# A change to a kernel

A Trainium2 kernel in raw Bass for eight cores. Each change is traced through the code before it is run; then its result is given, and at the end why.

## The inputs

From the reference program:

~~~python
D_MODEL = 1024
BATCH = 8
SEQ = 2048
DEPTH = 2
PLE_DIM = 256
HEAD_DIM = 64
DA_HEADS = 4
DA_V = 2 * HEAD_DIM
DA_QK = DA_HEADS * 2 * HEAD_DIM
DA_WIDTH = DA_HEADS * DA_V
MLA_HEADS = 8
MLA_NOPE = 64
MLA_ROPE = 32
MLA_V = 64
MLA_Q_RANK = 256
MLA_KV_RANK = 128
MLA_WIDTH = MLA_HEADS * MLA_V
SW_HEADS = 8
SW_KV_HEADS = 2
SW_GROUP = SW_HEADS // SW_KV_HEADS
SW_WINDOW = 128
SW_WIDTH = SW_HEADS * HEAD_DIM
N_BRANCHES = 3
REL_BUCKETS = 32
REL_MAX_DIST = 128
BIAS_HEADS = DA_HEADS + SW_HEADS
Q_BLOCK = 128
ROPE_THETA = 10000.0
EPS = 1e-6
NEG = -1e30
IN_SIZES = (DA_QK, DA_QK, DA_WIDTH, DA_WIDTH,
            MLA_Q_RANK, MLA_KV_RANK, MLA_ROPE, MLA_WIDTH,
            SW_HEADS * HEAD_DIM, SW_KV_HEADS * HEAD_DIM, SW_KV_HEADS * HEAD_DIM, SW_WIDTH,
            N_BRANCHES * D_MODEL)
IN_TOTAL = sum(IN_SIZES)
def setup_inputs(seed: int = 0) -> dict:
    key = jax.random.key(seed)
    ks = jax.random.split(key, 24)
    f32 = jnp.float32
    def nrm(k, shape, scale):
        return jax.random.normal(k, shape, f32) * scale
    def gain(k, shape):
        return 1.0 + 0.05 * jax.random.normal(k, shape, f32)
    start = jax.random.randint(ks[2], (BATCH, 1), 0, 4096, dtype=jnp.int32)
    positions = start + jnp.arange(SEQ, dtype=jnp.int32)[None, :]
    return {
        "x": nrm(ks[0], (BATCH, SEQ, D_MODEL), 1.0),
        "p": nrm(ks[1], (DEPTH, BATCH, SEQ, PLE_DIM), 1.0),
        "positions": positions,
        "rel_bias": nrm(ks[3], (REL_BUCKETS, BIAS_HEADS), 0.3),
        "norm_pre": gain(ks[4], (DEPTH, D_MODEL)),
        "norm_post": gain(ks[5], (DEPTH, D_MODEL)),
        "w_in": nrm(ks[6], (DEPTH, D_MODEL, IN_TOTAL), D_MODEL ** -0.5),
        "da_lambda": nrm(ks[7], (DEPTH, 4, HEAD_DIM), 0.1),
        "da_subln": gain(ks[8], (DEPTH, DA_V)),
        "mla_q_norm": gain(ks[9], (DEPTH, MLA_Q_RANK)),
        "mla_w_qb": nrm(ks[10], (DEPTH, MLA_Q_RANK, MLA_HEADS * (MLA_NOPE + MLA_ROPE)), MLA_Q_RANK ** -0.5),
        "mla_kv_norm": gain(ks[11], (DEPTH, MLA_KV_RANK)),
        "mla_w_kvb": nrm(ks[12], (DEPTH, MLA_KV_RANK, MLA_HEADS * (MLA_NOPE + MLA_V)), MLA_KV_RANK ** -0.5),
        "sw_sinks": nrm(ks[13], (DEPTH, SW_HEADS), 0.5),
        "w_br_a": nrm(ks[14], (DEPTH, DA_WIDTH, D_MODEL), DA_WIDTH ** -0.5),
        "w_br_b": nrm(ks[15], (DEPTH, MLA_WIDTH, D_MODEL), MLA_WIDTH ** -0.5),
        "w_br_c": nrm(ks[16], (DEPTH, SW_WIDTH, D_MODEL), SW_WIDTH ** -0.5),
        "w_out": nrm(ks[17], (DEPTH, D_MODEL, D_MODEL), D_MODEL ** -0.5),
        "w_ple_gate": nrm(ks[18], (DEPTH, D_MODEL, D_MODEL), D_MODEL ** -0.5),
        "w_ple_proj": nrm(ks[19], (DEPTH, PLE_DIM, D_MODEL), PLE_DIM ** -0.5),
    }
~~~

## The kernel

This version passes the check below. Parts that the changes do not touch are left out, as marked.

~~~python
import math
import numpy as np
import ml_dtypes
import concourse.bass as bass
import concourse.mybir as mybir
from concourse.ap import AP
from concourse.bass_utils import run_bass_kernel_spmd
F32 = mybir.dt.float32
BF16 = mybir.dt.bfloat16
I32 = mybir.dt.int32
U8 = mybir.dt.uint8
AF = mybir.ActivationFunctionType
ALU = mybir.AluOpType
AX = mybir.AxisListType
S_ = 2048
D_ = 1024
NT = 16
NL = 2
EPS = 1e-6
BIG = 1e30
IN_TOTAL = 7328
OFF = dict(a_q=0, a_k=512, a_v=1024, a_z=1536, b_lat=2048, b_z=2464,
           c_q=2976, c_k=3488, c_v=3616, c_z=3744, g=4256)
SCB = 96.0 ** -0.5
class Sem:
    def __init__(self, nc, name, seen):
        self.h = nc.alloc_semaphore(name)
        self.n = 0
        self.table = {}
        self.seen = seen.get(name, {})
        self.name = name
    def mark(self, *key, by=1):
        self.n += by
        self.table[key] = self.n
        return by
    def at(self, *key):
        return self.seen.get(key, 1)
def tile_of(st, s):
    return 8 + s // 2 if s % 2 == 0 else s // 2
C_HEADS = [0, 4, 1, 5, 2, 6, 3, 7]
JOBS = ([("a", hd, s) for hd in range(4) for s in range(16)]
        + [("b", hd, s) for hd in range(8) for s in range(16)]
        + [("c", hd, s) for hd in C_HEADS for s in range(4)])
NJ = len(JOBS)
NA = 64
NB = 128
def pieces(job):
    st, hd, s = job
    if st == "c":
        return [(0, 0, 1024)]
    n = (tile_of(st, s) + 1) * 128
    return [(m, c0, min(1024, n - c0)) for c0 in range(0, n, 1024) for m in range(2 if st == "a" else 1)]
def four(*k):
    return [k + (i,) for i in range(4)]
def eight(*k):
    return [k + (i,) for i in range(8)]
UNITS = {
# ... lines 58 to 72 left out
FIRST = [("aq", 0, i) for i in range(4)] + [("ak", 0, i) for i in range(4)]
def spread():
    after = {}
    heads = []
    for st, hd, s in JOBS:
        if (st, hd) not in heads:
# ... lines 79 to 100 left out
AFTER = spread()
LAG = 4
DUE = {n_ + LAG: [n_] for n_ in range(NJ)}
NSLOT = NJ + LAG + 4
RING = [(nm, hd) for hd in range(4) for nm in ("aq", "ak")] + [("cv",), ("ck",)] + [("cq", g) for g in range(4)]
NRING = 3
ZSEQ = [(nm, half) for nm in ("az", "bz", "cz") for half in range(2)]
def ring_key(u):
    return u[:-1] if u[:-1] in RING else None
def emit(seen):
    nc = bass.Bass("TRN2", target_bir_lowering=False)
    def DI(name, shape, dt):
        return nc.dram_tensor(name, list(shape), dt, kind="ExternalInput")
# ... lines 114 to 136 left out
    out_d = nc.dram_tensor("out", [S_, D_], F32, kind="ExternalOutput")
    scr_d = nc.dram_tensor("scr", [12, 383], F32, kind="Internal")
    bc_d = nc.dram_tensor("bc_scr", [128, 2 * 8 * 256], BF16, kind="Internal")
    xs_d = nc.dram_tensor("x_scr", [S_, D_], F32, kind="Internal")
    u_d = nc.dram_tensor("u_scr", [12, 128, S_], BF16, kind="Internal")
    ARENA = 212736
    arena = nc.alloc_sbuf_tensor("arena", [128, ARENA], U8)
    top = [0]
    def alloc(shape, dt, el):
        n = int(np.prod(shape))
        off = top[0]
        top[0] += (n * el + 63) // 64 * 64
        assert top[0] <= ARENA, ("SBUF overflow", top[0])
        return view(off, shape, dt, el)
    def view(off, shape, dt, el):
        n = int(np.prod(shape))
        a = arena[:, off:off + n * el].bitcast(dt)
        if len(shape) == 2:
            a = a.rearrange("p (a b) -> p a b", b=shape[1])
        elif len(shape) == 3:
            a = a.rearrange("p (a b c) -> p a b c", b=shape[1], c=shape[2])
        return a
    def f32(*shape): return alloc(shape, F32, 4)
    def b16(*shape): return alloc(shape, BF16, 2)
    def i32(*shape): return alloc(shape, I32, 4)
    def vf32(off, *shape): return view(off, shape, F32, 4)
    def vb16(off, *shape): return view(off, shape, BF16, 2)
    ps_t = nc.alloc_psum_tensor("ps", [128, 8, 512], F32)
    def PS(b, n=512): return ps_t[:, b, 0:n]
    def PSP(b): return ps_t[:, b:b + 2, :].rearrange("p a b -> p (a b)")
    def bcast_row(handle, off, n):
        return AP(handle, off, [[0, 128], [1, n]])
    sems = []
    def sem(name):
        s = Sem(nc, name, seen)
        sems.append(s)
        return s
# ... lines 174 to 189 left out
    s_wv = sem("dma_weights_v")
    s_wz = sem("dma_weights_z")
    s_wl = sem("dma_weights_latent")
    s_wu = sem("dma_weights_latent_up")
    s_S = sem("scores")
    s_T = sem("scores_in_sbuf")
    s_P = sem("probs")
    s_W = sem("probs_merged")
    s_PT = [sem("dma_probs_transposed_%d" % i) for i in range(4)]
    s_V = sem("pv_done")
    s_O = sem("o_copied")
    s_Od = sem("u_bc")
    s_pj = sem("projected")
    s_ev = sem("projection_copied")
    s_post = sem("projection_finished")
    s_pw = sem("pool_step")
    s_st = sem("latent_squares")
    s_rl = sem("latent_rstd")
    s_lT = [sem("dma_latent_transposed_%d" % i) for i in range(2)]
# ... lines 209 to 245 left out
    ident = b16(128)
# ... lines 247 to 286 left out
    SB = [f32(2048), f32(2048), f32(1024), f32(1024)]
# ... lines 288 to 293 left out
    UB = [vb16(o_v + 16384 + 4096 * p, NT, 128) for p in range(2)]
    o_y = top[0]
    PB = [b16(2048), b16(2048), b16(1024), b16(1024)]
    PT = [b16(16, 128), b16(16, 128), b16(8, 128), b16(8, 128)]
# ... lines 298 to 301 left out
    WR = [b16(8, 128) for _ in range(NRING)]
    o_tr = top[0]
    TR = [[f32(512), f32(512)], [f32(512), f32(512)]]
# ... lines 305 to 333 left out
    WG = [b16(8, 3, 128), b16(8, 3, 128)]
    WB = [b16(4, 3, 128), b16(4, 3, 128)]
# ... lines 336 to 352 left out
    G2 = PSP(4)
    P2 = PSP(6)
    def lam_init(l): return 0.8 - 0.6 * math.exp(-0.3 * l)
    def slot4(n):
        return (0, 2, 1, 3)[n % 4]
    def s_slots(n):
        if JOBS[n][0] == "a":
            return (0, 1) if n % 2 == 0 else (2, 3)
        return (slot4(n),)
    def wait_turned(h, l, n):
        if n >= 4:
            h.wait_ge(s_PT[n % 4].h, s_PT[n % 4].at(l, n - 4))
    def gate_of(st, hd):
        return (szC1 if st == "c" and hd >= 4 else szg[hd // 4]), (hd % 4) * 64
    def side_of(st, hd):
        return (hd // 2) % 2 if st == "b" else hd // 4
    def chunk_of(st, hd):
        return {"a": hd, "b": 4 + hd // 2, "c": 8 + hd // 2}[st]
    def d_col(n):
        return (n - NA) % 32 if JOBS[n][0] == "b" else (n % 8) * 4
    FILL = [[], []]
    for st_, hd_ in [("b", h_) for h_ in range(0, 8, 2)] + [("c", h_) for h_ in C_HEADS if h_ % 2 == 0]:
        FILL[side_of(st_, hd_)].append(chunk_of(st_, hd_))
    def units_before(n):
        out = []
        if n > 0:
            out += AFTER[(n - 1, len(pieces(JOBS[n - 1])) - 1)]
        if n < NJ:
            for p in range(len(pieces(JOBS[n])) - 1):
                out += AFTER[(n, p)]
        return out
    ALLU = FIRST + [u for n_ in range(NJ + 1) for u in units_before(n_)]
    UPOS = {u: i for i, u in enumerate(ALLU)}
    TMPU = [u for u in ALLU if u[0] in ("az", "bz", "cz", "lat", "kv", "bq")]
    TPOS = {u: i for i, u in enumerate(TMPU)}
    PAIR = {}
    np_ = 0
    for n_ in range(NJ):
        PAIR[n_] = 2 * (np_ % 2)
        np_ += len(pieces(JOBS[n_]))
    BAR = {}
    def stage_end(h, e, *dma):
        BAR[e] = BAR.get(e, 0) + 1
        for s in dma:
            h.wait_ge(s.h, s.n)
        h.drain().then_inc(s_bar.h, 1)
        h.wait_ge(s_bar.h, 5 * BAR[e])
    def pe_program(pe):
# ... lines 401 to 403 left out
        for hd in range(12):
# ... lines 405 to 408 left out
        for l in range(NL):
# ... lines 410 to 413 left out
            for c in range(8):
                wb = c % 2
                pe.wait_ge(s_w1[wb].h, s_w1[wb].at(l, c))
                for tb in range(4):
                    for br in range(3):
# ... lines 419 to 423 left out
                        for kc in range(4):
                            mm = pe.matmul(PS(pg + 1), WB[wb][:, kc, br, :], uT[:, br * 4 + kc, tb * 512:(tb + 1) * 512],
                                           start=kc == 0, stop=kc == 3)
                        mm.then_inc(s_g.h, s_g.mark(l, n))
                        n += 1
            stage_end(pe, "pe")
            def v_tile(t):
                if t >= 2:
                    pe.wait_ge(s_t1.h, s_t1.at(l, t - 2))
                for half in range(2):
                    for kc in range(8):
                        mm = pe.matmul(PS(2 * (t % 2) + half), y2[:, kc, t * 128:(t + 1) * 128], wout[:, kc, half * 512:(half + 1) * 512],
                                       start=kc == 0, stop=kc == 7)
                mm.then_inc(s_yo.h, s_yo.mark(l, t))
            def p_tile(t):
                if t > 0:
                    pe.wait_ge(s_tp.h, s_tp.at(l, t - 1))
                for half in range(2):
                    for kc in range(2):
                        mm = pe.matmul(PS(6 + half), pTl[:, kc, t * 128:(t + 1) * 128], wpp[:, kc, half * 512:(half + 1) * 512],
                                       start=kc == 0, stop=kc == 1)
                mm.then_inc(s_pp.h, s_pp.mark(l, t))
            pe.wait_ge(s_w2[0].h, s_w2[0].at(l))
            v_tile(0)
# ... lines 448 to 453 left out
            for t in range(NT):
# ... lines 455 to 457 left out
                for half in range(2):
                    for kc in range(8):
                        mm = pe.matmul(PS(4 + half), x1T[t % 3][:, kc, :], wpg[:, kc, half * 512:(half + 1) * 512], start=kc == 0, stop=kc == 7)
                mm.then_inc(s_pg.h, s_pg.mark(l, t))
                if t + 3 < NT:
                    v_tile(t + 3)
                if t + 1 < NT:
                    p_tile(t + 1)
            stage_end(pe, "pe")
    def pe_attention(pe, l):
        pair_free = {}
        o_free = {}
        piece_no = [0]
        def project(u):
            pos = UPOS[u]
            b = 6 + pos % 2
            kind = u[0]
            if pos >= 2:
                pe.wait_ge(s_ev.h, s_ev.at(l, ALLU[pos - 2]))
            ring = ring_key(u)
            if ring is not None and u[-1] == 0:
                slot = RING.index(ring) % NRING
                pe.wait_ge(s_wr[slot].h, s_wr[slot].at(l, ring))
            if kind in ("aq", "ak", "ck", "cq"):
                w = WR[RING.index(ring) % NRING]
                tb = u[-1]
                for kc in range(8):
                    mm = pe.matmul(PS(b), w[:, kc, :], hT[:, kc, tb * 512:(tb + 1) * 512], start=kc == 0, stop=kc == 7)
# ... lines 486 to 530 left out
            else:
                w = WR[RING.index(ring) % NRING]
                for t4 in range(4):
                    t = 4 * u[1] + t4
                    for kc in range(8):
                        mm = pe.matmul(PS(b)[:, t4 * 128:(t4 + 1) * 128], hT[:, kc, t * 128:(t + 1) * 128], w[:, kc, :],
                                       start=kc == 0, stop=kc == 7)
            mm.then_inc(s_pj.h, s_pj.mark(l, u))
        def scores(n, p):
            st, hd, s = JOBS[n]
# ... lines 541 to 543 left out
            if pair in pair_free:
                fs, fk = pair_free[pair]
                pe.wait_ge(fs.h, fs.at(*fk))
            if st == "c":
                kvh, g = hd // 4, hd % 4
                for half in range(2):
# ... lines 550 to 554 left out
                    for t2 in range(2):
# ... lines 556 to 559 left out
                        mm = pe.matmul(ps[:, t2 * 256 + lo:(t2 + 1) * 256], q, kr[0][kvh * 64:kvh * 64 + 64, k0:(i + 1) * 128],
                                       start=False, stop=True, skip_group_check=True)
                mm.then_inc(s_S.h, s_S.mark(l, n, p))
                pair_free[pair] = (s_P, (l, n))
                return
# ... lines 565 to 567 left out
            for half in range((w + 511) // 512):
# ... lines 569 to 573 left out
                if near < b:
                    if st == "a":
                        for part in range(2):
                            mm = pe.matmul(ps[:, near - a:b - a], ident, bA[:, part, hd, near - (i - 1) * 128:b - (i - 1) * 128],
                                           start=False, stop=True, skip_group_check=True)
                    else:
                        mm = pe.matmul(ps[:, near - a:b - a], ident, maskB[:, near - i * 128:b - i * 128],
                                       start=False, stop=True, skip_group_check=True)
            mm.then_inc(s_S.h, s_S.mark(l, n, p))
            pair_free[pair] = (s_T, (l, n, p))
        def product(n):
            st, hd, s = JOBS[n]
            bank = 4 + (n % 2 if st == "c" else (n // 4) % 2)
            if bank in o_free and (st == "c" or n % 4 == 0):
                fs, fk = o_free[bank]
                pe.wait_ge(fs.h, fs.at(*fk))
            pt = PT[slot4(n)]
            pe.wait_ge(s_PT[n % 4].h, s_PT[n % 4].at(l, n))
            if st == "a":
                i = tile_of(st, s)
                if hd == 0:
                    pe.wait_ge(s_ev.h, s_ev.at(l, ("av", i)))
                for j in range(i + 1):
                    mm = pe.matmul(PS(bank)[:, (n % 4) * 128:(n % 4 + 1) * 128], pt[:, j, :],
                                   v_all[hd // 2][:, j, (hd % 2) * 128:(hd % 2 + 1) * 128], start=j == 0, stop=j == i)
                o_free[bank] = (s_O, (l, n // 4))
            elif st == "b":
                i = tile_of(st, s)
                if s == 0:
                    pe.wait_ge(s_ev.h, s_ev.at(l, ("bv", hd // 2, 3)))
                for j in range(i + 1):
                    mm = pe.matmul(PS(bank)[:, (n % 4) * 64:(n % 4 + 1) * 64], pt[:, j, :],
                                   vB[hd // 2][:, j, (hd % 2) * 64:(hd % 2 + 1) * 64], start=j == 0, stop=j == i)
                o_free[bank] = (s_Od, (l, st, hd, s // 4))
            else:
                if hd == 0 and s == 0:
                    pe.wait_ge(s_cvp.h, s_cvp.at(l))
                k0 = (hd // 4) * 64
                for i4 in range(4):
                    i = 4 * s + i4
                    o = PS(bank)[:, i4 * 64:(i4 + 1) * 64]
                    pe.matmul(o, pt[:, 2 * i4, :], cvp[:, max(i - 1, 0), k0:k0 + 64], start=True, stop=False)
                    mm = pe.matmul(o, pt[:, 2 * i4 + 1, :], cv[:, i, k0:k0 + 64], start=False, stop=True)
                o_free[bank] = (s_Od, (l, st, hd, s))
            mm.then_inc(s_V.h, s_V.mark(l, n))
        for u in FIRST:
            project(u)
        for n in range(NSLOT):
            np_ = len(pieces(JOBS[n])) if n < NJ else 1
            for p in range(np_):
                if n < NJ:
                    st, hd, s = JOBS[n]
                    if p == 0 and s == 0:
                        if st == "a":
                            pe.wait_ge(s_ev.h, s_ev.at(l, ("ak", hd, 3)))
                        elif st == "b":
                            pe.wait_ge(s_qT[hd % 2].h, s_qT[hd % 2].at(l, hd))
                            pe.wait_ge(s_ev.h, s_ev.at(l, ("bk", hd, 3)))
                            if hd == 1:
                                pe.wait_ge(s_kr1.h, s_kr1.at(l))
                        else:
                            pe.wait_ge(s_ev.h, s_ev.at(l, ("cq", hd % 4, 3)))
                            if hd == 0:
                                pe.wait_ge(s_sk.h, s_sk.at(l, "set"))
                    scores(n, p)
                if p == 0:
                    for j in DUE.get(n, []):
                        product(j)
                if n < NJ:
                    for u in AFTER[(n, p)]:
                        project(u)
    def act_attention(act, l):
        def finish(u):
            kind = u[0]
            b = 6 + UPOS[u] % 2
            act.wait_ge(s_pj.h, s_pj.at(l, u))
            if u in TPOS and TPOS[u] >= 2:
                act.wait_ge(s_post.h, s_post.at(l, TMPU[TPOS[u] - 2]))
            if u in TPOS:
                ta, tb_ = TR[TPOS[u] % 2]
            if kind in ("aq", "cq"):
                ins = act.activation(out=qr[u[1] % 2][:, u[2] * 512:(u[2] + 1) * 512], in_=PS(b), func=AF.Copy, scale=-0.125)
            elif kind == "ak":
                ins = act.activation(out=kr[u[1] % 2][:, u[2] * 512:(u[2] + 1) * 512], in_=PS(b), func=AF.Copy)
            elif kind == "ck":
                ins = act.activation(out=kr[0][:, u[1] * 512:(u[1] + 1) * 512], in_=PS(b), func=AF.Copy)
            elif kind == "av":
                for pr_ in range(2):
                    ins = act.activation(out=v_all[pr_][:, u[1], :], in_=PS(b)[:, pr_ * 256:(pr_ + 1) * 256], func=AF.Copy)
            elif kind in ("az", "bz", "cz"):
                act.activation(out=ta, in_=PS(b), func=AF.Copy, scale=1.0 if kind == "az" else 0.5)
                ins = act.activation(out=tb_, in_=PS(b), func=AF.Tanh, scale=0.5)
            elif kind == "lat":
                t = u[1]
                if t > 0:
                    act.wait_ge(s_st.h, s_st.at(l, t - 1))
                act.activation(out=sqj[:, 0:256], in_=PS(b)[:, 0:256], func=AF.Square, accum_out=sql[:, t:t + 1])
                act.activation(out=sqj[:, 256:384], in_=PS(b)[:, 256:384], func=AF.Square, accum_out=sql[:, 16 + t:17 + t]
                               ).then_inc(s_st.h, s_st.mark(l, t))
                act.activation(out=krraw[:, t, :], in_=PS(b)[:, 384:416], func=AF.Copy)
                ins = act.activation(out=ta[:, 0:256], in_=PS(b)[:, 0:256], func=AF.Copy)
            elif kind == "kv":
                if u[1] == 0:
                    act.wait_ge(s_rl.h, s_rl.at(l))
                for t4 in range(4):
                    t = 4 * u[1] + t4
                    ins = act.activation(out=ta[:, t4 * 128:(t4 + 1) * 128], in_=PS(b)[:, t4 * 128:(t4 + 1) * 128], func=AF.Copy,
                                         scale=rsl[:, 16 + t:17 + t])
            elif kind == "bq":
                if u == ("bq", 0, 0):
                    act.wait_ge(s_uz.h, s_uz.at(l))
                ins = act.activation(out=ta[:, 0:384], in_=PS(b)[:, 0:384], func=AF.Copy)
            elif kind == "bk":
                if u[1] == 0 and u[2] == 0:
                    act.wait_ge(s_krT.h, s_krT.at(l))
                ins = act.activation(out=kr[u[1] % 2][0:64, u[2] * 512:(u[2] + 1) * 512], in_=PS(b)[0:64, :], func=AF.Copy)
            elif kind == "bv":
                ins = act.activation(out=vB[u[1]][:, 4 * u[2]:4 * u[2] + 4, :], in_=PS(b).rearrange("p (t a) -> p t a", a=128), func=AF.Copy)
            else:
                if u[1] == 0:
                    act.wait_ge(s_qT[1].h, s_qT[1].at(l, 7))
                for full in (cvp, cv):
                    ins = act.activation(out=full[:, 4 * u[1]:4 * u[1] + 4, :], in_=PS(b).rearrange("p (t a) -> p t a", a=128), func=AF.Copy)
            ins.then_inc(s_ev.h, s_ev.mark(l, u))
        def probs(n):
            st, hd, s = JOBS[n]
            last = len(pieces(JOBS[n])) - 1
            if st == "c":
                act.wait_ge(s_T.h, s_T.at(l, n, 0))
                wait_turned(act, l, n)
                src = PSP(PAIR[n]).rearrange("p (a b) -> p a b", b=256)
                dst = PB[slot4(n)].rearrange("p (a b) -> p a b", b=256)
                for i4 in range(4):
                    ins = act.activation(out=dst[:, i4, :], in_=src[:, i4, :], func=AF.Exp, scale=-1.0, bias=mn4[:, n % 2, i4:i4 + 1],
                                         accum_out=dB[:, d_col(n) + i4:d_col(n) + i4 + 1])
                ins.then_inc(s_P.h, s_P.mark(l, n))
                return
            N = (tile_of(st, s) + 1) * 128
            if st == "a":
                for m in range(2):
                    act.wait_ge(s_T.h, s_T.at(l, n, last - 1 + m))
                    buf = SB[s_slots(n)[m]]
                    dcol = d0[:, hd % 2, s:s + 1] if m == 0 else d1[:, n % 4:n % 4 + 1]
                    ins = act.activation(out=buf[:, 0:N], in_=buf[:, 0:N], func=AF.Exp, scale=-1.0,
                                         bias=mn[:, 4 * (n % 4) + 2 * m + (last // 2):4 * (n % 4) + 2 * m + (last // 2) + 1], accum_out=dcol)
                ins.then_inc(s_P.h, s_P.mark(l, n))
            else:
                act.wait_ge(s_T.h, s_T.at(l, n, last))
                wait_turned(act, l, n)
                act.activation(out=PB[slot4(n)][:, 0:N], in_=SB[s_slots(n)[0]][:, 0:N], func=AF.Exp, scale=-1.0,
                               bias=mn[:, 4 * (n % 4) + last:4 * (n % 4) + last + 1], accum_out=dB[:, d_col(n):d_col(n) + 1]).then_inc(s_P.h, s_P.mark(l, n))
        def o_copy(n):
            st, hd, s = JOBS[n]
# ... lines 727 to 730 left out
            if s in (3, 11) and hd > 0:
                act.wait_ge(s_nw.h, s_nw.at("rows", l, hd - 1, half))
                act.wait_ge(s_ua.h, s_ua.at(l, hd - 1, half))
            act.wait_ge(s_sq.h, s_sq.n)
            for k in range(4):
                act.activation(out=oj[:, k, :], in_=PS(bank)[:, k * 128:(k + 1) * 128], func=AF.Square, accum_out=sqA[:, s - 3 + k:s - 2 + k]
                               ).then_inc(s_sq.h, s_sq.mark(l, n, k))
            act.activation(out=Ocp[half][:, (gi % 2) * 4:(gi % 2) * 4 + 4, :], in_=PS(bank).rearrange("p (a b) -> p a b", b=128), func=AF.Copy
                           ).then_inc(s_O.h, s_O.mark(l, gi))
        act.wait_ge(s_lm.h, s_lm.at(l, "dots"))
        act.activation(out=stat[:, 38:40], in_=stat[:, 36:38], func=AF.Exp).then_inc(s_le.h, s_le.mark(l))
        for u in FIRST:
            finish(u)
        for n in range(NSLOT):
            if n <= NJ:
                for u in units_before(n):
                    finish(u)
            if n < NJ:
                probs(n)
            for j in DUE.get(n, []):
                if JOBS[j][0] == "a" and j % 4 == 3:
                    o_copy(j)
    def act_program(act):
        act.wait_ge(s_setv.h, s_setv.at("red"))
        act.activation(out=w1, in_=w2, func=AF.Sin, scale=0.5).then_inc(s_seta.h, s_seta.mark("s1"))
        act.wait_ge(s_setv.h, s_setv.at("abs"))
        act.activation(out=ang, in_=ang, func=AF.Sin, scale=-0.5, bias=halfpi[:, 0:1]).then_inc(s_seta.h, s_seta.mark("s2"))
        for t in range(NT):
            act.wait_ge(s_xl[t // 4].h, s_xl[t // 4].at("first", t // 4))
            if t > 0:
                act.wait_ge(s_sq.h, s_sq.n)
            act.activation(out=junk0, in_=xall[:, t, :], func=AF.Square, accum_out=stat[:, t:t + 1]).then_inc(s_sq.h, s_sq.mark("x", t))
        stage_end(act, "act")
        for l in range(NL):
            act_attention(act, l)
            stage_end(act, "act")
            for n in range(96):
                act.wait_ge(s_g.h, s_g.at(l, n))
                if n >= 2:
                    act.wait_ge(s_ac.h, s_ac.at(l, n - 2))
                act.activation(out=Tsb[n % 2], in_=PS(2 * (n % 4)), func=AF.Tanh, scale=0.5).then_inc(s_tg.h, s_tg.mark(l, n))
            stage_end(act, "act")
            def square(t):
                act.wait_ge(s_yo.h, s_yo.at(l, t))
                if t >= 2:
                    act.wait_ge(s_ysq.h, s_ysq.at(l, t - 2))
                    act.wait_ge(s_t1.h, s_t1.at(l, t - 2))
                act.activation(out=yj[t % 2], in_=V2[t % 2], func=AF.Square, accum_out=stat[:, t % 2:t % 2 + 1]).then_inc(s_ysq.h, s_ysq.mark(l, t))
            def cast(t):
                act.wait_ge(s_xr.h, s_xr.at(l, t))
                if t >= 2:
                    act.wait_ge(s_xt[(t - 2) % 3].h, s_xt[(t - 2) % 3].at(l, t - 2))
                act.activation(out=x1b[t % 2], in_=xt[t % 5], func=AF.Copy).then_inc(s_xb.h, s_xb.mark(l, t))
            square(0)
            square(1)
# ... lines 786 to 788 left out
            for t in range(NT):
                act.wait_ge(s_pg.h, s_pg.at(l, t))
                if t >= 2:
                    act.wait_ge(s_pf.h, s_pf.at(l, t - 2))
                act.activation(out=Tg[t % 2], in_=G2, func=AF.Tanh, scale=0.5).then_inc(s_pt.h, s_pt.mark(l, t))
                if t + 2 < NT:
                    cast(t + 2)
                if t + 3 < NT:
                    square(t + 3)
                if l + 1 < NL:
# ... lines 799 to 801 left out
                    if t >= 2:
                        act.wait_ge(s_hn.h, s_hn.at(l + 1, t - 2))
                    act.activation(out=yj[2], in_=xt[t % 5], func=AF.Square, accum_out=stat[:, 2 + t % 2:3 + t % 2]).then_inc(s_xq.h, s_xq.mark(l, t))
            stage_end(act, "act")
    def rsqrt_steps(dve, y, n, o, done, *key):
# ... lines 807 to 823 left out
    def dve_attention(dve, l):
        def minima(n):
            st, hd, s = JOBS[n]
            if st == "c":
                dve.wait_ge(s_S.h, s_S.at(l, n, 0))
                if n - NA - NB >= 2:
                    dve.wait_ge(s_P.h, s_P.at(l, n - 2))
                dve.tensor_reduce(out=mn4[:, n % 2, :], in_=PSP(PAIR[n]).rearrange("p (a b) -> p a b", b=256), axis=AX.X, op=ALU.min
                                  ).then_inc(s_T.h, s_T.mark(l, n, 0))
                return
            pair = PAIR[n]
            for p, (m, c0, w) in enumerate(pieces(JOBS[n])):
                dve.wait_ge(s_S.h, s_S.at(l, n, p))
                if c0 == 0:
                    if st == "a" and n >= 2 and m == 0:
                        dve.wait_ge(s_W.h, s_W.at(l, n - 2))
                    if st == "b":
                        if n - NA >= 4:
                            dve.wait_ge(s_P.h, s_P.at(l, n - 4))
                        else:
                            dve.wait_ge(s_W.h, s_W.at(l, 62 + n % 2))
# ... lines 845 to 853 left out
        def merge(n):
            st, hd, s = JOBS[n]
            N = (tile_of(st, s) + 1) * 128
            a, b = SB[s_slots(n)[0]], SB[s_slots(n)[1]]
            c = cc[:, n % 4:n % 4 + 1]
            rc = cc[:, 4 + n % 4:5 + n % 4]
            dve.wait_ge(s_P.h, s_P.at(l, n))
            if n >= 4:
                dve.wait_ge(s_W.h, s_W.at(l, n - 4))
# ... lines 863 to 870 left out
        def a_scale(n):
            st, hd, s = JOBS[n]
            half = s // 8
            dve.wait_ge(s_O.h, s_O.at(l, n // 4))
            dve.wait_ge(s_nw.h, s_nw.n)
            if hd > 0:
# ... lines 877 to 879 left out
            dve.wait_ge(s_nw.h, s_nw.n)
            dve.scalar_tensor_tensor(out=nv[:, 0:8], in0=sqA[:, 8 * half:8 * half + 8], scalar=1.0 / 128.0, in1=nc_[:, 0:8], op0=ALU.mult, op1=ALU.add
                                     ).then_inc(s_nw.h, s_nw.mark("rows", l, hd, half))
            rsqrt_steps(dve, rsA[:, 8 * half:8 * half + 8], 8, 0, s_ra, l, hd, half)
        def bc_scale(n):
            st, hd, s = JOBS[n]
            q4 = s // 4 if st == "b" else s
            side = side_of(st, hd)
            z, z0 = gate_of(st, hd)
            bank = 4 + (n % 2 if st == "c" else (n // 4) % 2)
            dve.wait_ge(s_V.h, s_V.at(l, n))
            if q4 == 0 and hd % 4 == 0:
                dve.wait_ge(s_post.h, s_post.at(l, (st + "z", hd // 4, 7)))
            if q4 == 0 and hd % 2 == 0:
                k = FILL[side].index(chunk_of(st, hd))
                if k > 0:
                    dve.wait_ge(s_uB[side].h, s_uB[side].at(l, FILL[side][k - 1]))
                else:
                    dve.wait_ge(s_ua.h, s_ua.at(l, 3, 1))
            dve.wait_ge(s_nw.h, s_nw.n)
            dve.wait_ge(s_Od.h, s_Od.n)
            c = d_col(n - 3 if st == "b" else n)
            dve.reciprocal(out=rdB, in_=dB[:, c:c + 4]).then_inc(s_nw.h, s_nw.mark())
            dve.wait_ge(s_nw.h, s_nw.n)
            for k in range(4):
                i = tile_of(st, s - 3 + k) if st == "b" else 4 * s + k
                ins = dve.scalar_tensor_tensor(out=UB[side][:, i, (hd % 2) * 64:(hd % 2 + 1) * 64], in0=PS(bank)[:, k * 64:(k + 1) * 64],
                                               scalar=rdB[:, k:k + 1], in1=z[:, i, z0:z0 + 64], op0=ALU.mult, op1=ALU.mult)
            ins.then_inc(s_Od.h, s_Od.mark(l, st, hd, q4))
        dve.wait_ge(s_row.h, s_row.at(l, "rows"))
        dve.scalar_tensor_tensor(out=fT[:, 0:64], in0=lamb[:, 0:64], scalar=1.0, in1=lamb[:, 64:128], op0=ALU.mult, op1=ALU.mult,
                                 accum_out=stat[:, 36:37])
        dve.scalar_tensor_tensor(out=fT[:, 64:128], in0=lamb[:, 128:192], scalar=1.0, in1=lamb[:, 192:256], op0=ALU.mult, op1=ALU.mult,
                                 accum_out=stat[:, 37:38]).then_inc(s_lm.h, s_lm.mark(l, "dots"))
        dve.tensor_scalar(out=gsub, in0=gsub, scalar1=0.5 * (1.0 - lam_init(l)), scalar2=None, op0=ALU.mult).then_inc(s_lm.h, s_lm.mark(l, "gsub"))
        dve.wait_ge(s_le.h, s_le.at(l))
# ... lines 916 to 948 left out
    def dve_program(dve):
# ... lines 950 to 957 left out
        MAGIC = 12582912.0
# ... lines 959 to 988 left out
        for hd in range(12):
# ... lines 990 to 1018 left out
            def scale(k, src, eps):
                return dve.tensor_scalar(out=nv[:, k:k + 1], in0=src, scalar1=1.0 / D_, scalar2=eps, op0=ALU.mult, op1=ALU.add)
            def post(t):
                if t >= 2:
                    dve.wait_ge(s_xr.h, s_xr.at(l, t - 2))
                dve.scalar_tensor_tensor(out=t1[t % 2], in0=V2[t % 2], scalar=stat[:, 8:9], in1=gpost, op0=ALU.mult, op1=ALU.mult
                                         ).then_inc(s_t1.h, s_t1.mark(l, t))
            def nxt(t):
                if t >= 2:
                    dve.wait_ge(s_hT[t % 2].h, s_hT[t % 2].at(l + 1, t - 2))
                dve.scalar_tensor_tensor(out=hn[t % 2], in0=xt[t % 5], scalar=stat[:, 9:10], in1=gpre, op0=ALU.mult, op1=ALU.mult
                                         ).then_inc(s_hn.h, s_hn.mark(l + 1, t))
# ... lines 1031 to 1065 left out
        def w_in(dst, c0, ncols):
            return pool.dma_start(out=dst, in_=AP(win_d, l * D_ * IN_TOTAL + c0, [[IN_TOTAL, 128], [128 * IN_TOTAL, 8], [1, ncols]]))
        def own():
            pool.wait_ge(s_post.h, s_post.n)
            pool.wait_ge(s_pw.h, s_pw.n)
            pool.wait_ge(s_ua.h, s_ua.n)
            pool.wait_ge(s_cvp.h, s_cvp.n)
# ... lines 1073 to 1087 left out
        def load_z(k):
            if k < len(ZSEQ):
                nm, half = ZSEQ[k]
                w_in(Wz, OFF[nm[0] + "_z"] + 256 * half, 256).then_inc(s_wz.h, s_wz.mark(l, ZSEQ[k], by=16))
# ... lines 1092 to 1161 left out
        def krope():
            x1, x2 = krraw[:, :, 0:16], krraw[:, :, 16:32]
            pool.wait_ge(s_ev.h, s_ev.at(l, ("lat", 15)))
            pool.wait_ge(s_post.h, s_post.n)
            pool.tensor_tensor(out=krm[0], in0=x1, in1=cosT, op=ALU.mult)
            pool.tensor_tensor(out=krm[1], in0=x2, in1=sinT, op=ALU.mult)
            pool.tensor_tensor(out=krm[2], in0=x2, in1=cosT, op=ALU.mult)
            pool.tensor_tensor(out=krm[3], in0=x1, in1=sinT, op=ALU.mult).then_inc(s_pw.h, s_pw.mark())
            pool.wait_ge(s_pw.h, s_pw.n)
            pool.wait_ge(s_kvT.h, s_kvT.at(l))
            pool.tensor_tensor(out=q_tm[:, :, 64:80], in0=krm[0], in1=krm[1], op=ALU.subtract)
            pool.tensor_tensor(out=q_tm[:, :, 80:96], in0=krm[2], in1=krm[3], op=ALU.add).then_inc(s_uz.h, s_uz.mark(l))
# ... lines 1174 to 1215 left out
            def rows(dst, handle, base, stride, nkc, c0, ncols):
                return pool.dma_start(out=dst, in_=AP(handle, base + c0, [[stride, 128], [128 * stride, nkc], [1, ncols]]))
            def load_c(c):
                wb = c % 2
                if c >= 2:
                    pool.wait_ge(s_g.h, s_g.at(l, 12 * (c - 2) + 11))
                for br in range(3):
                    pool.dma_start(out=WG[wb][:, :, br, :], in_=AP(win_d, l * D_ * IN_TOTAL + OFF["g"] + br * 1024 + c * 128,
                                                                   [[IN_TOTAL, 128], [128 * IN_TOTAL, 8], [1, 128]])
                                   ).then_inc(s_w1[wb].h, s_w1[wb].mark(l, c, by=16))
                    rows(WB[wb][:, :, br, :], wbr_d[br], l * 512 * D_, D_, 4, c * 128, 128).then_inc(s_w1[wb].h, s_w1[wb].mark(l, c, by=16))
# ... lines 1227 to 1250 left out
                pool.wait_ge(s_t1.h, s_t1.at(l, t))
                pool.wait_ge(s_xl[t % 5].h, s_xl[t % 5].at(l, t))
                pool.tensor_tensor(out=xt[t % 5], in0=xt[t % 5], in1=t1[t % 2], op=ALU.add).then_inc(s_xr.h, s_xr.mark(l, t))
            stage_end(pool, "pool")
    def sp_attention(sp, l):
        def row(out, in_):
            sp.dma_start(out=out, in_=in_).then_inc(s_row.h, s_row.mark(l, "rows", by=16))
        def turn_probs(n):
            st, hd, s = JOBS[n]
            if n >= 4:
                sp.wait_ge(s_V.h, s_V.at(l, n - 4))
            if st == "a":
                sp.wait_ge(s_W.h, s_W.at(l, n))
            else:
                sp.wait_ge(s_P.h, s_P.at(l, n))
            nb = 8 if st == "c" else tile_of(st, s) + 1
            sp.dma_start_transpose(out=PT[slot4(n)][:, 0:nb, :], in_=PB[slot4(n)][:, 0:nb * 128]).then_inc(s_PT[n % 4].h, s_PT[n % 4].mark(l, n, by=16))
        def unit_turn(u):
            if u[0] == "lat":
# ... lines 1270 to 1286 left out
        for n in range(NSLOT):
# ... lines 1288 to 1307 left out
            for j in DUE.get(n - 2, []):
                st, hd, s = JOBS[j]
                if st != "a" and hd % 2 == 1 and s == (15 if st == "b" else 3):
                    side = side_of(st, hd)
                    ch = chunk_of(st, hd)
                    k = FILL[side].index(ch)
                    sp.wait_ge(s_Od.h, s_Od.at(l, st, hd, 3))
                    if k > 0:
                        sp.wait_ge(s_ud[side].h, s_ud[side].at(l, FILL[side][k - 1]))
                    sp.dma_start_transpose(out=stg[side].rearrange("p (a b) -> p a b", b=128), in_=UB[side].rearrange("p a b -> p (a b)")
                                           ).then_inc(s_uB[side].h, s_uB[side].mark(l, ch, by=16))
            for j in DUE.get(n - 3, []):
                st, hd, s = JOBS[j]
# ... lines 1321 to 1336 left out
        def const(out, in_):
            sp.dma_start(out=out, in_=in_).then_inc(s_const.h, s_const.mark("all", by=16))
# ... lines 1339 to 1368 left out
            def load_x(t):
                if t >= 5:
                    sp.wait_ge(s_out[t % 5].h, s_out[t % 5].at(l, t - 5))
                    if l + 1 < NL:
                        sp.wait_ge(s_hn.h, s_hn.at(l + 1, t - 5))
                sp.dma_start(out=xt[t % 5], in_=src.ap()[t * 128:(t + 1) * 128, :]).then_inc(s_xl[t % 5].h, s_xl[t % 5].mark(l, t, by=16))
            def turn_x(t):
                sp.wait_ge(s_xb.h, s_xb.at(l, t))
                if t >= 3:
                    sp.wait_ge(s_pg.h, s_pg.at(l, t - 3))
                sp.dma_start_transpose(out=x1T[t % 3], in_=x1b[t % 2]).then_inc(s_xt[t % 3].h, s_xt[t % 3].mark(l, t, by=16))
            def turn_h(t):
                sp.wait_ge(s_hn.h, s_hn.at(l + 1, t))
                sp.dma_start_transpose(out=hT[:, :, t * 128:(t + 1) * 128], in_=hn[t % 2]).then_inc(s_hT[t % 2].h, s_hT[t % 2].mark(l + 1, t, by=16))
# ... lines 1383 to 1404 left out
        def _(h): pe_program(h)
        @block.scalar
        def _(h): act_program(h)
        @block.vector
        def _(h): dve_program(h)
        @block.gpsimd
        def _(h): pool_program(h)
        @block.sync
        def _(h): sp_program(h)
    return nc, {s.name: s.table for s in sems}
def build():
    return emit(emit({})[1])[0]
def _t5_bucket_np(n):
    n = np.maximum(n, 0)
    nf = np.maximum(n, 1).astype(np.float32)
    large = 16 + (np.log(nf / np.float32(16)) / np.float32(math.log(8.0)) * np.float32(16)).astype(np.int32)
    large = np.minimum(large, 31)
    return np.where(n < 16, n, large)
def host_consts():
    ident = np.eye(128, dtype=np.float32).astype(ml_dtypes.bfloat16)
    J = np.ascontiguousarray(np.eye(128, dtype=np.float32)[::-1])
# ... lines 1426 to 1436 left out
    return dict(ident=ident, J=J, oh=oh, invf=invf, mask=mask)
# ... lines 1438 to 1455 left out
_NC_CACHE = {}
def kernel(**inputs):
    if "nc" not in _NC_CACHE:
        _NC_CACHE["nc"] = build()
    nc = _NC_CACHE["nc"]
    maps = prep_inputs(inputs)
    res = run_bass_kernel_spmd(nc, maps, core_ids=list(range(8)))
    out = np.stack([np.asarray(r["out"]) for r in res.results], axis=0)
    return out.astype(np.float32)
~~~

## The check

Each version is built for the chip and then run in the instruction-level simulator with its race detector on. The run must end, and the outputs must be finite and agree with the reference within bounds. A version can fail by a data race, a semaphore race, a deadlock, NaN or inf, wrong values, a read of memory that it has not written, or a refusal by the build. The simulator fills memory that was never written with NaN and refuses most reads of bytes that still belong to an earlier tile. The race detector takes semaphore waits and drains, with what follows from them, as order. Queue order serves between TensorE's matmuls and transposes, except in the row-tile case below; on another engine it does not order a compute instruction's write after an earlier compute instruction's read, whatever the distance. It also counts as data races, when nothing orders them, two engines on one PSUM bank and 32-partition quadrant, reads included; two matmuls from different row tiles of one tiling mode into one bank and quadrant; and two Pool instructions in which different Q7 cores both read or both write the same 16 partitions, the cores being counted from each operand's start partition. A wait on an engine's compute instruction covers its earlier compute instructions. Most reads of SBUF or PSUM bytes last written under another tensor's name are refused, padding included.

## Change 1, to the kernel above

~~~diff
--- before.py
+++ after.py
@@ -196,6 +196,8 @@
     s_P = sem("probs")
     s_W = sem("probs_merged")
     s_PT = [sem("dma_probs_transposed_%d" % i) for i in range(4)]
+    s_tr = sem("probs_transposed_in_psum")
+    s_tc = sem("probs_transposed_copied")
     s_V = sem("pv_done")
     s_O = sem("o_copied")
     s_Od = sem("u_bc")
@@ -359,9 +361,21 @@
         if JOBS[n][0] == "a":
             return (0, 1) if n % 2 == 0 else (2, 3)
         return (slot4(n),)
+    def by_pe(n):
+        return JOBS[n][0] != "a" and n % 2 == 1
     def wait_turned(h, l, n):
-        if n >= 4:
+        if n >= 4 and by_pe(n - 4):
+            h.wait_ge(s_tr.h, s_tr.at(l, n - 4))
+        elif n >= 4:
             h.wait_ge(s_PT[n % 4].h, s_PT[n % 4].at(l, n - 4))
+    def o_place(n):
+        st = JOBS[n][0]
+        if st == "a":
+            return 4 + (n // 4) % 2, (n % 4) * 128
+        if st == "b":
+            return 4 + (n // 4) % 2, (n % 4) * 64
+        return 4 + n % 2, 0
+    TP = ps_t[:, 6, :].bitcast(BF16)
     def gate_of(st, hd):
         return (szC1 if st == "c" and hd >= 4 else szg[hd // 4]), (hd % 4) * 64
     def side_of(st, hd):
@@ -382,7 +396,15 @@
                 out += AFTER[(n, p)]
         return out
     ALLU = FIRST + [u for n_ in range(NJ + 1) for u in units_before(n_)]
-    UPOS = {u: i for i, u in enumerate(ALLU)}
+    NFIRST = ALLU.index(("bq", 1, 0))
+    UBANK = {u: 6 + i % 2 if i < NFIRST else 7 for i, u in enumerate(ALLU)}
+    UPREV = {}
+    last_ = {}
+    for u in ALLU:
+        if UBANK[u] in last_:
+            UPREV[u] = last_[UBANK[u]]
+        last_[UBANK[u]] = u
+    ULAST6 = last_[6]
     TMPU = [u for u in ALLU if u[0] in ("az", "bz", "cz", "lat", "kv", "bq")]
     TPOS = {u: i for i, u in enumerate(TMPU)}
     PAIR = {}
@@ -469,11 +491,10 @@
         o_free = {}
         piece_no = [0]
         def project(u):
-            pos = UPOS[u]
-            b = 6 + pos % 2
+            b = UBANK[u]
             kind = u[0]
-            if pos >= 2:
-                pe.wait_ge(s_ev.h, s_ev.at(l, ALLU[pos - 2]))
+            if u in UPREV:
+                pe.wait_ge(s_ev.h, s_ev.at(l, UPREV[u]))
             ring = ring_key(u)
             if ring is not None and u[-1] == 0:
                 slot = RING.index(ring) % NRING
@@ -583,18 +604,21 @@
             pair_free[pair] = (s_T, (l, n, p))
         def product(n):
             st, hd, s = JOBS[n]
-            bank = 4 + (n % 2 if st == "c" else (n // 4) % 2)
+            bank, o0 = o_place(n)
             if bank in o_free and (st == "c" or n % 4 == 0):
                 fs, fk = o_free[bank]
                 pe.wait_ge(fs.h, fs.at(*fk))
             pt = PT[slot4(n)]
-            pe.wait_ge(s_PT[n % 4].h, s_PT[n % 4].at(l, n))
+            if by_pe(n):
+                pe.wait_ge(s_tc.h, s_tc.at(l, n))
+            else:
+                pe.wait_ge(s_PT[n % 4].h, s_PT[n % 4].at(l, n))
             if st == "a":
                 i = tile_of(st, s)
                 if hd == 0:
                     pe.wait_ge(s_ev.h, s_ev.at(l, ("av", i)))
                 for j in range(i + 1):
-                    mm = pe.matmul(PS(bank)[:, (n % 4) * 128:(n % 4 + 1) * 128], pt[:, j, :],
+                    mm = pe.matmul(PS(bank)[:, o0:o0 + 128], pt[:, j, :],
                                    v_all[hd // 2][:, j, (hd % 2) * 128:(hd % 2 + 1) * 128], start=j == 0, stop=j == i)
                 o_free[bank] = (s_O, (l, n // 4))
             elif st == "b":
@@ -602,7 +626,7 @@
                 if s == 0:
                     pe.wait_ge(s_ev.h, s_ev.at(l, ("bv", hd // 2, 3)))
                 for j in range(i + 1):
-                    mm = pe.matmul(PS(bank)[:, (n % 4) * 64:(n % 4 + 1) * 64], pt[:, j, :],
+                    mm = pe.matmul(PS(bank)[:, o0:o0 + 64], pt[:, j, :],
                                    vB[hd // 2][:, j, (hd % 2) * 64:(hd % 2 + 1) * 64], start=j == 0, stop=j == i)
                 o_free[bank] = (s_Od, (l, st, hd, s // 4))
             else:
@@ -611,11 +635,22 @@
                 k0 = (hd // 4) * 64
                 for i4 in range(4):
                     i = 4 * s + i4
-                    o = PS(bank)[:, i4 * 64:(i4 + 1) * 64]
+                    o = PS(bank)[:, o0 + i4 * 64:o0 + (i4 + 1) * 64]
                     pe.matmul(o, pt[:, 2 * i4, :], cvp[:, max(i - 1, 0), k0:k0 + 64], start=True, stop=False)
                     mm = pe.matmul(o, pt[:, 2 * i4 + 1, :], cv[:, i, k0:k0 + 64], start=False, stop=True)
                 o_free[bank] = (s_Od, (l, st, hd, s))
             mm.then_inc(s_V.h, s_V.mark(l, n))
+        def turn(n):
+            st, hd, s = JOBS[n]
+            pe.wait_ge(s_P.h, s_P.at(l, n))
+            if n - 2 >= NA:
+                pe.wait_ge(s_tc.h, s_tc.at(l, n - 2))
+            else:
+                pe.wait_ge(s_ev.h, s_ev.at(l, ULAST6))
+            nb = 8 if st == "c" else tile_of(st, s) + 1
+            for j in range(nb):
+                mm = pe.transpose(TP[:, j * 128:(j + 1) * 128], PB[slot4(n)][:, j * 128:(j + 1) * 128], ident)
+            mm.then_inc(s_tr.h, s_tr.mark(l, n))
         for u in FIRST:
             project(u)
         for n in range(NSLOT):
@@ -639,13 +674,15 @@
                 if p == 0:
                     for j in DUE.get(n, []):
                         product(j)
+                    if 0 <= n - 3 < NJ and by_pe(n - 3):
+                        turn(n - 3)
                 if n < NJ:
                     for u in AFTER[(n, p)]:
                         project(u)
     def act_attention(act, l):
         def finish(u):
             kind = u[0]
-            b = 6 + UPOS[u] % 2
+            b = UBANK[u]
             act.wait_ge(s_pj.h, s_pj.at(l, u))
             if u in TPOS and TPOS[u] >= 2:
                 act.wait_ge(s_post.h, s_post.at(l, TMPU[TPOS[u] - 2]))
@@ -737,6 +774,12 @@
                                ).then_inc(s_sq.h, s_sq.mark(l, n, k))
             act.activation(out=Ocp[half][:, (gi % 2) * 4:(gi % 2) * 4 + 4, :], in_=PS(bank).rearrange("p (a b) -> p a b", b=128), func=AF.Copy
                            ).then_inc(s_O.h, s_O.mark(l, gi))
+        def turned(n):
+            st, hd, s = JOBS[n]
+            nb = 8 if st == "c" else tile_of(st, s) + 1
+            act.wait_ge(s_tr.h, s_tr.at(l, n))
+            act.activation(out=PT[slot4(n)][:, 0:nb, :].rearrange("p a b -> p (a b)"), in_=TP[:, 0:nb * 128], func=AF.Copy
+                           ).then_inc(s_tc.h, s_tc.mark(l, n))
         act.wait_ge(s_lm.h, s_lm.at(l, "dots"))
         act.activation(out=stat[:, 38:40], in_=stat[:, 36:38], func=AF.Exp).then_inc(s_le.h, s_le.mark(l))
         for u in FIRST:
@@ -745,6 +788,8 @@
             if n <= NJ:
                 for u in units_before(n):
                     finish(u)
+            if 0 <= n - 3 < NJ and by_pe(n - 3):
+                turned(n - 3)
             if n < NJ:
                 probs(n)
             for j in DUE.get(n, []):
@@ -886,7 +931,7 @@
             q4 = s // 4 if st == "b" else s
             side = side_of(st, hd)
             z, z0 = gate_of(st, hd)
-            bank = 4 + (n % 2 if st == "c" else (n // 4) % 2)
+            bank, o0 = o_place(n - 3 if st == "b" else n)
             dve.wait_ge(s_V.h, s_V.at(l, n))
             if q4 == 0 and hd % 4 == 0:
                 dve.wait_ge(s_post.h, s_post.at(l, (st + "z", hd // 4, 7)))
@@ -903,7 +948,7 @@
             dve.wait_ge(s_nw.h, s_nw.n)
             for k in range(4):
                 i = tile_of(st, s - 3 + k) if st == "b" else 4 * s + k
-                ins = dve.scalar_tensor_tensor(out=UB[side][:, i, (hd % 2) * 64:(hd % 2 + 1) * 64], in0=PS(bank)[:, k * 64:(k + 1) * 64],
+                ins = dve.scalar_tensor_tensor(out=UB[side][:, i, (hd % 2) * 64:(hd % 2 + 1) * 64], in0=PS(bank)[:, o0 + k * 64:o0 + (k + 1) * 64],
                                                scalar=rdB[:, k:k + 1], in1=z[:, i, z0:z0 + 64], op0=ALU.mult, op1=ALU.mult)
             ins.then_inc(s_Od.h, s_Od.mark(l, st, hd, q4))
         dve.wait_ge(s_row.h, s_row.at(l, "rows"))
@@ -1257,6 +1302,8 @@
             sp.dma_start(out=out, in_=in_).then_inc(s_row.h, s_row.mark(l, "rows", by=16))
         def turn_probs(n):
             st, hd, s = JOBS[n]
+            if by_pe(n):
+                return
             if n >= 4:
                 sp.wait_ge(s_V.h, s_V.at(l, n - 4))
             if st == "a":
~~~

### Trace

1. Hunks in order.
   - Semaphores `s_tr` (PE to ACT) and `s_tc` (ACT to PE) are added.
   - `by_pe` selects odd b and c jobs. `wait_turned` chooses `s_tr` or `s_PT`. `o_place` gives bank and column. `TP` is bank 6 viewed as BF16.
   - `UPOS` gives way to `UBANK`, `UPREV`, `ULAST6`: banks 6 and 7 alternate before `("bq", 1, 0)`, and only bank 7 is used from there.
   - `project` waits on `UPREV`; `product` uses `o_place` and `s_tc`; the new `turn` transposes PB into TP.
   - The PE loop calls `turn(n - 3)`; `finish` uses `UBANK`; ACT gains `turned`, TP to PT.
   - `bc_scale` uses `o_place`; SP `turn_probs` returns early for `by_pe`.

2. Sizes. NA = 64, so an odd b job has odd s, and `tile_of` gives s // 2, which is 0 to 7; nb is at most 8. A c job has nb = 8. TP holds 2 KiB / 2 = 1024 columns, and 8 × 128 = 1024: exactly one bank. `slot4` maps n%4 = 1 to 2 and 3 to 3, where PB is `b16(1024)` and PT is `b16(8, 128)`. Even jobs, with up to 16 blocks, stay on the DMA. The sizes fit.

3. Operands of `pe.transpose(TP[...], PB[...], ident)`. PB and ident are bf16, and the output is bf16 through the bitcast. The Trainium skill's PSUM page says a transpose writes the input dtype, two slots per word, right for unit step and even runs on 4-byte starts. Each block starts at 256·j bytes with 128 elements. Every transpose clears bits of the bank but not data, and nothing accumulates in TP, so eight blocks share a bank safely. ACT may read PSUM at any dtype. All legal.

4. Layout. The DMA form filled `PT[:, j, :]` with the transpose of `PB[:, j*128:(j+1)*128]`. `TP[p, j*128+t]` = `PB[t, j*128+p]`, and the copy flattens `PT[:, 0:nb, :]` in the same order. Columns copied are 0 to nb*128, all written by the loop. PB is filled to N = nb*128 for b and 4 × 256 for c before `s_P`. Same values, no unwritten byte.

5. Bank 6 among turns. n = 65: n-2 = 63 < 64, so `pe.wait_ge(s_ev.h, s_ev.at(l, ULAST6))`; ACT's read of the last bank 6 projection is done. n = 67 waits `s_tc(65)`; n = 193 waits `s_tc(191)`; n = 223 waits `s_tc(221)`. `turned(n)` waits `s_tr(n)`. PE write and ACT read of the bank therefore alternate. Projections from `("bq", 1, 0)` on go to bank 7, so none returns to bank 6 in this layer. The next layer comes after `stage_end`.

6. Is `ULAST6` projected before `turn(65)`? `turn(65)` stands in PE slot 68 after `product(64)` and before `AFTER[(68, 0)]`. If `ULAST6` came at slot 68 or later, PE would wait for its own later instruction. Its place depends on `spread` and `UNITS`, both partly left out. `ULAST6` is at most two units before `("bq", 1, 0)`, a unit for head b1, which starts at n = 80. Printed lines place no unit late, so nothing shown makes a cycle; this remains unproven.

7. Bank 7 at the changeover. `last_` tracks by bank, so unit NFIRST waits for the last earlier unit on bank 7, and later units wait for the immediate predecessor. ACT finishes units in the same order, using the same `UBANK`. Could two units in one `AFTER[(n, p)]` jam? The second project needs `finish` of the first. For the last piece that is at ACT slot n+1, after `turned(n-3)` and `probs(n)`; those need `turn(n-3)` and `scores(n)`, both earlier in PE slot n. For an earlier piece it is in `units_before(n)`, before ACT's `turned`. `finish` of a temporary unit also waits `s_post` of two temporaries before; where that is issued is in left-out Pool lines. For a pair, that dependency lies before the pair, so no printed line closes a cycle.

8. The new ACT wait, `s_tr(n-3)` in slot n. PE reaches it after `scores(n, 0)` and `product(n-4)`. Does that loop back to ACT?
   - Scores for b need earlier `s_T`, whose minima need `s_P(n-5)` or older; c scores need `s_P(n-2)`.
   - `product(n-4)` for an odd job needs `s_tc(n-4)`, from ACT slot n-1; for an even job it needs SP's transpose, which needs `s_P(n-4)`.
   - For c it also needs `s_Od` of job n-6, whose `bc_scale` needs products issued earlier and possibly `s_uB`.
   For c head 2 (n = 208) the needed `s_uB` fill is head 1's, job 203, SP slot 209. It needs `s_Od` of 203, and `product(210)`, the first to wait for head 2's scaling, stands in slot 214. The gap holds. For c head 4 (n = 196), the fill is job 191's at SP slot 197, and the dependent product is 198 in slot 202. The printed dependencies run backwards only.

9. PB reuse. `probs(n)` for n = 69 waits `s_tr(65)`, marked on the last transpose, in PE slot 68. Completion covers earlier PE reads. n = 65 and 67 refer to 61 and 63, which are a jobs still on `s_PT`. Even jobs have n-4 even, hence `s_PT`. No wait in `wait_turned` asks for a mark that was dropped.

10. PT reuse, with SP's `s_wait` on `s_V(n-4)` gone for odd jobs. `turned(69)` overwrites PT[2], read by `product(65)` in PE slot 69; `turn(69)` is in slot 72, and its `s_tr` covers that product. n = 65: `product(61)` waited `s_PT` of its DMA and precedes `turn(65)`, so DMA write and PE read are both covered. `product(n)` reads after `s_tc(n)`. Layer two's SP write follows the stage barrier. Closed by `act.wait_ge(s_tr.h, s_tr.at(l, n))`.

11. Other waits removed with SP's block: `s_P(n)` moves to `turn`. The printed fill on SP waits `s_Od` itself. dB is reused 32 jobs later in b and 8 in c, through `s_T` from DVE after `bc_scale`, unchanged. Left-out lines that used `s_PT` of odd jobs cannot be judged.

12. `o_place` in `bc_scale`: a b call has s%4 = 3, so n-3 is a multiple of 4, giving the same bank and offset 0, as the old k*64; c gives offset 0. `product` offsets equal the old ones.

13. Tail. NJ = 224 and NSLOT = 232. `turn(223)` and `turned(223)` run in slot 226, `product(223)` in slot 227. With np_ = 1 beyond NJ, p == 0 is still entered. `s_tr` and `s_tc` are each incremented by one engine in order, so no semaphore race shows.

14. Weighing. Riskiest new access: PE transposes into bank 6 beside ACT's reads, closed by `s_tc(n-2)` and `ULAST6`. The residual risk is a deadlock through the unseen spacing of units in steps 6 and 7. No fault follows from the printed lines, so a pass is expected.

Verdict before the run: it passes the check (chance of passing: 80 in 100).

### Result

The version passed the check. It also gave the right result on a Trainium2 chip.

## Why change 1 passed

A near version failed with a data race:

~~~text
PsumBankConflict: PSUM bank conflict (core 0): DVE READ(ps) and the earlier PE WRITE(ps) both use PSUM bank 4, partitions 0-31, and nothing orders them: the earlier instruction is PE instruction #2363 and engine DVE is only synchronized with PE instructions through #2357.
Prior Instruction I-2865 :  PE Matmult out=[dt.float32@ps_set+2368:[[4096, 128], [1, 64]]] in=[dt.bfloat16@arena_set+36736:[[106368, 128], [1, 64]], dt.bfloat16@arena_set+59264:[[106368, 128], [1, 128]]] start_tensor_calc=False stop_tensor_calc=True tile_size=(128, 128) tile_position=(0, 0)  update:S[pv_done]++1
[cut]
~~~

From that version to this one (the hunks that bear on the fault; 6 others are left out):

~~~diff
--- before.py
+++ after.py
@@ -374,7 +374,7 @@
             return 4 + (n // 4) % 2, (n % 4) * 128
         if st == "b":
-            return 4, 256 * ((n // 4) % 2) + (n % 4) * 64
-        return 4, 256 * (n % 2)
-    TP = ps_t[:, 5, :].bitcast(BF16)
+            return 4 + (n // 4) % 2, (n % 4) * 64
+        return 4 + n % 2, 0
+    TP = ps_t[:, 6, :].bitcast(BF16)
     def gate_of(st, hd):
         return (szC1 if st == "c" and hd >= 4 else szg[hd // 4]), (hd % 4) * 64
@@ -599,7 +606,6 @@
             st, hd, s = JOBS[n]
             bank, o0 = o_place(n)
-            place = (bank, o0 // 256) if st != "a" else (bank, 0)
-            if place in o_free and (st == "c" or n % 4 == 0):
-                fs, fk = o_free[place]
+            if bank in o_free and (st == "c" or n % 4 == 0):
+                fs, fk = o_free[bank]
                 pe.wait_ge(fs.h, fs.at(*fk))
             pt = PT[slot4(n)]
@@ -624,5 +629,5 @@
                     mm = pe.matmul(PS(bank)[:, o0:o0 + 64], pt[:, j, :],
                                    vB[hd // 2][:, j, (hd % 2) * 64:(hd % 2 + 1) * 64], start=j == 0, stop=j == i)
-                o_free[place] = (s_Od, (l, st, hd, s // 4))
+                o_free[bank] = (s_Od, (l, st, hd, s // 4))
             else:
                 if hd == 0 and s == 0:
~~~

The change needs a PSUM bank for the transposes `turn` writes. The easiest way to break it is to take that bank from the PV outputs. The near version did: TP had bank 5, so `o_place` put b groups in halves of bank 4 (`return 4, 256 * ((n // 4) % 2) + (n % 4) * 64`), and its `o_free` was keyed by half. PE could then write one half while DVE's `bc_scale` read the other.

The message fits. Element 2368 is 4 × 512 + 320, column 320 = 256 + 64, so a b job with n % 4 = 1 in the upper half; a c product's last matmul would sit at column 448. It carries `pv_done`, and DVE is ordered only through PE #2357, not #2363. The DVE read is likely the lower half's group; the message does not name it.

Here `return 4 + (n // 4) % 2, (n % 4) * 64` alternates banks, and `if bank in o_free` makes reuse of a bank wait for `s_Od` of its last group. The deciding rule is the detector's and the PSUM page's: two engines on one bank and quadrant collide, disjoint columns included. TP goes to bank 6, which projections leave at `NFIRST`, closed by `s_ev.at(l, ULAST6)`.

The trace in hindsight. Step 5 holds: bank 6 alternates between PE's transposes and ACT's copies through `s_tr(n)` and `s_tc(n-2)`, after the `ULAST6` wait. Step 12 found that the PV banks and offsets equal the old ones, but did not say that separate banks are what keeps PE from DVE; the near run shows that. Steps 6, 7 and 11 rested on left-out lines (`spread`, `UNITS`, other users of `s_PT`), and step 6's reading of `("bq", 1, 0)` as head b1's unit was a guess. The pass settles the deadlock doubts of 6 and 7 and the doubt of 11 for the simulator, and the separate chip run gave the right result.

To carry over. When a change frees a PSUM bank by packing two engines' alternating buffers into halves of another bank, check the order per bank and quadrant, because disjoint columns still collide. Then check which wait guards the bank's reuse.
